# A change to a kernel

A Trainium2 kernel in raw Bass. Each change is traced through the code before it is run; then its result is given, and at the end why.

## The inputs

From the reference program:

~~~python
D_MODEL = 2048
BATCH = 1
SEQ = 256
DEPTH = 1
RMS_EPS = 1e-6
ROPE_THETA = 10000.0
MIX_WIDTH = D_MODEL
HG_WIDTH = MIX_WIDTH // 2
HG_DK = 128
HG_DV = 128
HG_HEADS = HG_WIDTH // HG_DV
HG_CHUNK = 64
NSA_WIDTH = MIX_WIDTH - HG_WIDTH
NSA_DH = 64
NSA_HEADS = NSA_WIDTH // NSA_DH
NSA_KV = 2
NSA_REP = NSA_HEADS // NSA_KV
CMP_LEN = 32
CMP_STRIDE = 16
CMP_HIDDEN = 256
SEL_LEN = 64
SEL_TOP = 16
WINDOW = 512
Q_BLOCK = 128
MEM_LEN = 256
X_HEADS = 4
X_DH = 128
D_FF = ((8 * D_MODEL // 3) + 255) // 256 * 256
IN_SIZES = (HG_HEADS * HG_DK, HG_HEADS * HG_DK, HG_WIDTH, HG_WIDTH,
            NSA_WIDTH,
            NSA_KV * NSA_DH, NSA_KV * NSA_DH,
            NSA_KV * NSA_DH, NSA_KV * NSA_DH,
            NSA_KV * NSA_DH, NSA_KV * NSA_DH,
            NSA_HEADS * 3)
D_IN = sum(IN_SIZES)
kernel_name = "hybrid_hgrn2_nsa_macaron_layer"
~~~

The reference program's inputs, by name, type and shape:

~~~text
x: float32 [1, 256, 2048]
mem: float32 [1, 256, 2048]
positions: int32 [1, 256]
ffn1_norm: float32 [1, 2048]
ffn1_w_gate: float32 [1, 2048, 5632]
ffn1_w_up: float32 [1, 2048, 5632]
ffn1_w_down: float32 [1, 5632, 2048]
mix_norm: float32 [1, 2048]
w_in: float32 [1, 2048, 5936]
hgrn_lb_logits: float32 [2, 1024]
hgrn_out_norm: float32 [1, 1024]
nsa_cmp_pe: float32 [1, 32, 64]
nsa_cmp_k_w1: float32 [1, 2048, 256]
nsa_cmp_k_w2: float32 [1, 256, 64]
nsa_cmp_v_w1: float32 [1, 2048, 256]
nsa_cmp_v_w2: float32 [1, 256, 64]
w_out: float32 [1, 2048, 2048]
xattn_norm: float32 [1, 2048]
mem_norm: float32 [1, 2048]
xattn_wq: float32 [1, 2048, 512]
xattn_wk: float32 [1, 2048, 512]
xattn_wv: float32 [1, 2048, 512]
xattn_wo: float32 [1, 512, 2048]
ffn2_norm: float32 [1, 2048]
ffn2_w_gate: float32 [1, 2048, 5632]
ffn2_w_up: float32 [1, 2048, 5632]
ffn2_w_down: float32 [1, 5632, 2048]
final_norm: float32 [2048]
~~~

## The kernel

This version passes the check below. Parts that the changes do not touch are left out, as marked.

~~~python
from contextlib import ExitStack
import concourse.bass as bass
from concourse import mybir
P = 128
F32 = mybir.dt.float32
F32R = mybir.dt.float32r
I32 = mybir.dt.int32
U8 = mybir.dt.uint8
ALU = mybir.AluOpType
ACT = mybir.ActivationFunctionType
AX_X = mybir.AxisListType.X
D = 2048
SEQ = 256
NT = SEQ // P
MEM = 256
EPS = 1e-6
D_FF = 5632
HG_HEADS, HG_D = 8, 128
HG_W = HG_HEADS * HG_D
NSA_HEADS, NSA_KV, DH = 16, 2, 64
REP = NSA_HEADS // NSA_KV
CMP_LEN, CMP_STRIDE, CMP_HIDDEN = 32, 16, 256
N_CMP = (SEQ - CMP_LEN) // CMP_STRIDE + 1
CPAD = 16
X_HEADS, X_DH = 4, 128
D_IN = 4 * HG_W + NSA_HEADS * DH + 6 * NSA_KV * DH + NSA_HEADS * 3
C_NSA = 4 * HG_W
C_KV = NSA_HEADS * DH
C_GATE = C_KV + 6 * NSA_KV * DH
W_NSA = C_GATE + NSA_HEADS * 3
W_Z = (W_NSA + 63) // 64 * 64
# ... lines 32 to 39 left out
SLOTS = 4
KD = D // P
KF = D_FF // P
U_G = KD // KT_U
# ... lines 44 to 46 left out
IN_GROUPS = ([(C_NSA + C_KV, NW), (C_NSA + C_KV + NW, D_IN - C_NSA - C_KV - NW),
# ... lines 48 to 94 left out
N_F1, N_MEM, N_MIX, N_XA, N_F2, N_FIN = range(6)
LEVELS = [1, 2, 4, 8, 16, 32, 64]
def layer_program(nc, a, c, out):
    with ExitStack() as ctx:
        def sem(name):
            return ctx.enter_context(nc.semaphore(name))
# ... lines 101 to 133 left out
        inv_f = put("inv_f", [P, DH // 2], F32)
# ... lines 135 to 137 left out
        sin_t = put("sin_t", [P, NT, DH // 2], F32)
        cos_t = put("cos_t", [P, NT, DH // 2], F32)
        ang = nc.alloc_sbuf_tensor_at("ang", [P, 4, NT, DH // 2], F32, offset=ang_at)
# ... lines 141 to 144 left out
        lb_w = put("lb_w", [P, 5, HG_HEADS], F32)
        w2 = put("w2", [P, 2, 2, DH], F32)
# ... lines 147 to 161 left out
        z_n = place("z_n", [P, NT, W_Z], 32768)
# ... lines 163 to 167 left out
        rtmp = place("rtmp", [P, 4, NSA_HEADS * DH // 2], o1 + 12288)
# ... lines 169 to 176 left out
        v_blk = place("v_blk", [P, NSA_KV, REP * DH], o2 + 3584)
# ... lines 178 to 186 left out
        probT = place("probT", [P, 2, 512], o1 + 20992)
# ... lines 188 to 196 left out
        fT = place_xt("fT", [P, HG_HEADS, SEQ])
        qfT = place_xt("qfT", [P, HG_HEADS, SEQ])
        kgT = place_xt("kgT", [P, HG_HEADS, SEQ])
        tots = {1: fT}
        for m in LEVELS[1:]:
            tots[m] = place_xt(f"tot{m}", [P, HG_HEADS, SEQ // m])
        hst = place("hst", [P, 4, NT, HG_HEADS], 88576)
        att = place("att", [P, HG_HEADS, NT, P], 0)
        att_x = place("att_x", [P, HG_HEADS, P], 8192)
        lvl_f32 = place("lvl_f32", [P, len(LEVELS), P // 2], 86016)
        lvl_mask = place("lvl_mask", [P, len(LEVELS), P // 2], 88064, U8)
# ... lines 208 to 216 left out
        psum = ctx.enter_context(nc.psum_tensor("psum", [P, 8, 512], F32))
# ... lines 218 to 241 left out
        x_loaded = [sem(f"x_loaded{i}") for i in range(4)]
# ... lines 243 to 281 left out
        p_ready = sem("p_ready")
        p_turned = sem("p_turned")
        pT_ready = sem("pT_ready")
        pv_done = sem("pv_done")
        o_hi = sem("o_hi")
        o_taken = sem("o_taken")
# ... lines 288 to 293 stand in the diff
        dg_done = sem("dg_done")
# ... lines 295 to 300 stand in the diff
        ho_done = sem("ho_done")
        ho_sq = sem("ho_sq")
        ho_gated = sem("ho_gated")
        ho_var = sem("ho_var")
        ho_std = sem("ho_std")
        g_silu = sem("g_silu")
        mix_ready = sem("mix_ready")
# ... lines 308 to 331 left out
        block = ctx.enter_context(nc.Block())
        def cols(w, j, c0, width):
            return w[KT_U * P * j:KT_U * P * (j + 1), c0:c0 + width].rearrange("(k p) n -> p k n", p=P)
        def dyn_cols(w, j, chunk):
            return w[KT_U * P * j:KT_U * P * (j + 1), bass.ts(chunk, NW)].rearrange("(k p) n -> p k n", p=P)
        @block.sync
        def _(sp):
# ... lines 339 to 352 left out
            def gate_up(u0, wg, wu, k0):
# ... lines 354 to 359 left out
                with sp.Fori(1, FF_CHUNKS) as ch:
                    for k, w in enumerate((wg, wu)):
                        for j in range(U_G):
                            kk = U_G * k + j
                            load(u0 + 2 * U_G * ch + kk, (u0 + kk) % SLOTS, dyn_cols(w, j, ch))
# ... lines 365 to 378 left out
            for i, (g, j) in enumerate(MID):
                if i == 2 * U_G:
                    sp.wait_ge(z_ready, 1)
                    sp.dma_start(lvl_f32[:], c["lvl_mask"]).then_inc(mask_loaded, 16)
# ... lines 383 to 402 left out
            sp.dma_start(fnorm[:], a["fn"].rearrange("(o n) -> o n", o=1).broadcast_to([P, D]))\
              .then_inc(fn_loaded, 16)
            down(U_DN2, a["d2"])
            for t in range(NT):
                rows = slice(t * P, (t + 1) * P)
                sp.wait_ge(out_ready, 2 * t + 1)
                sp.dma_start(out[rows, 0:C_ACT], x[:, t, 0:C_ACT]).then_inc(stored, 16)
                sp.wait_ge(out_scaled, t + 1)
                sp.dma_start(out[rows, C_ACT:D - NW], x[:, t, C_ACT:D - NW]).then_inc(stored, 16)
                sp.wait_ge(out_ready, 2 * t + 2)
                sp.dma_start(out[rows, D - NW:], hb[:, t, :]).then_inc(stored, 16)
            sp.wait_ge(stored, 16 * 6)
        @block.scalar
        def _(act):
# ... lines 417 to 421 left out
            def split(u, slot, turn_no, first=False):
# ... lines 423 to 425 left out
                nc.scalar.activation(w_hi[:, slot], w_raw[:, slot], ACT.Copy).then_inc(w_hi_ready, 1)
# ... lines 427 to 430 left out
            def fill(n):
                for _ in range(n):
                    step(U_IN + mid[0])
                    mid[0] += 1
            def take(b, pos, dst, kt, scale=None, junk=None):
                act.wait_ge(turned, b + 1)
                if scale is None:
                    nc.scalar.activation(dst[:, kt:kt + 4, :] if isinstance(kt, int) else dst[:, bass.ts(kt[0], 4), :],
                                         turn[pos], ACT.Copy).then_inc(turn_hi, 1)
                    return
                for j in range(4):
                    last = nc.scalar.activation(dst[:, kt + j, :], turn[pos][:, j, :], ACT.Copy,
                                                scale=vec[:, scale + j:scale + j + 1])
                last.then_inc(turn_hi, 1)
            def squares(src, norm, n):
                for t in range(NT):
                    last = nc.scalar.activation(sg[:, t, :], src[:, t, n * NW:(n + 1) * NW], ACT.Square,
                                                accum_out=ss[:, norm, t, n:n + 1])
                last.then_inc(sq_done, 1)
                sq[0] += 1
                act.wait_ge(sq_done, sq[0])
# ... lines 452 to 455 left out
            def load_x(n):
                act.dma_start(x[:, :, n * NW:(n + 1) * NW],
                              a["x"][:, n * NW:(n + 1) * NW].rearrange("(t p) n -> p t n", p=P))\
                   .then_inc(x_loaded[n], 16)
# ... lines 460 to 468 left out
            def split_cols(dst, kt, src, k0, scale, done, count=4):
                for j in range(count):
                    last = nc.scalar.activation(dst[:, kt + j, :], src[:, k0 + j, :], ACT.Copy,
                                                scale=vec[:, scale + j:scale + j + 1])
# ... lines 473 to 490 left out
            def ffn_up(u0, norm, b_h, b_x3, s_x3, base_c, base_x):
                def body(ch, first):
                    for k in range(2 if first and base_c else 0, 2 * U_G):
# ... lines 494 to 500 left out
                            take(b_h - 1 + ch, 0, ffT_hi, (ch - 1,))
                        if first and base_c and k in (2, 3, 5):
                            n = D_CHUNKS - 1 if k == 5 else k - 1
                            act.wait_ge(x_ready, base_x + n + 1)
                            squares(x, norm, n)
# ... lines 506 to 518 stand in the diff
                        if k == (U_G - 1 if base_c or not first else U_G + 5):
                            act.wait_ge(unit_done, u0 + 2 * U_G * ch + U_G)
                            if first:
                                if base_c:
                                    act.wait_ge(h_ready, base_c)
                            else:
# ... lines 525 to 528 left out
                            for t in range(NT):
                                last = nc.scalar.activation(sg[:, t, :], src[:, t, :], ACT.Silu,
                                                            scale=rstd[:, norm, t:t + 1])
# ... lines 532 to 535 left out
            def ffn_down(u0, norm, b_h, b_x, s_x, xr):
                for n in range(D_CHUNKS):
                    for k in range(U_D):
                        step(u0 + U_D * n + k)
                        if k == 4:
                            if n == 0:
                                take(b_h + FF_CHUNKS - 1, 0, ffT_hi, KF - 4)
                            elif b_x is not None:
                                take(b_x + n - 1, 0, xT_hi, 4 * (n - 1), s_x + 4 * (n - 1))
                        if b_x is not None:
# ... lines 546 to 549 left out
                            if (n, k) == (2, 10):
                                act.wait_ge(lb_exp, 1)
                                nc.scalar.activation(lb_w[:, 2:4, :], lb_w[:, 0:2, :], ACT.Exp).then_inc(lb_exp, 1)
# ... lines 553 to 556 left out
                    if b_x is None and n == D_CHUNKS - 1:
                        nc.scalar.activation(std[:, norm, :], rstd[:, N_F2, :], ACT.Sqrt)
                        for t in range(NT):
# ... lines 560 to 565 left out
                            nc.scalar.activation(x[:, t, C_ACT:D - NW], x[:, t, C_ACT:D - NW], ACT.Copy,
                                                 scale=rstd[:, norm, t:t + 1]).then_inc(out_scaled, 1)
                        return
                    act.wait_ge(x_ready, xr + n + 1)
                    squares(x, norm, n)
            ffn_up(U_GU1, N_F1, B_H1, None, None, 0, 0)
# ... lines 572 to 577 left out
            for t in range(NT):
                last = nc.scalar.activation(gate[:, t], z_n[:, t, C_GATE:W_NSA].rearrange("p (h b) -> p h b", b=3),
# ... lines 580 to 582 left out
            for b in range(2):
                act.wait_ge(q_turned, b + 1)
                nc.scalar.activation(qT[:, 4 * b:4 * b + 4, :], turn[b], ACT.Copy).then_inc(q_taken, 1)
            fill(FILL_Q)
            act.wait_ge(k_turned, 1)
            nc.scalar.activation(kT[:].rearrange("p b g s -> p (b g) s"), turn[0], ACT.Copy).then_inc(k_taken, 1)
            act.wait_ge(blk_ready, 1)
            nc.scalar.activation(blk_hi[:], blk[:], ACT.Copy).then_inc(blk_hi_ready, 1)
# ... lines 591 to 599 left out
            for t in range(NT):
                act.wait_ge(sc_ready, t + 1)
                nc.scalar.activation(pc[:, t, :], pc[:, t, :], ACT.Exp, scale=DH ** -0.5).then_inc(ec_ready, 1)
            fill(FILL_PC)
            act.wait_ge(pc_turned, 1)
            nc.scalar.activation(pcT[0:REP * N_CMP], psum[0:REP * N_CMP, 6, :].rearrange("p (t g s) -> p t g s", t=NT, g=2),
                                 ACT.Copy).then_inc(pcT_ready, 1)
            def width(i):
                return P if i < 8 else 2 * P
            def exps(i):
                t, h0 = i // 8, 2 * (i % 8)
                act.wait_ge(s_taken, i + 1)
                for hh in range(2):
                    for b in range(2):
                        w = width(i)
                        r = prob[i % 3][:, hh, b * w:(b + 1) * w]
                        last = nc.scalar.activation(r, r, ACT.Exp, scale=DH ** -0.5,
                                                    bias=mx[:, t, h0 + hh, b:b + 1],
                                                    accum_out=sm[:, t, h0 + hh, b:b + 1])
                last.then_inc(e_ready, 1)
            def takeT(m):
                act.wait_ge(p_turned, m + 1)
                if m >= 2:
                    act.wait_ge(pv_done, m - 1)
                w = 2 * width(m // 2)
                nc.scalar.activation(probT[:, m % 2, 0:w], psum[:, 6, 0:w], ACT.Copy).then_inc(pT_ready, 1)
            hg_at = [0]
            def recurrence_step():
                k = hg_at[0]
                hg_at[0] += 1
                if k == 0:
# ... lines 631 to 636 stand in the diff
                        nc.scalar.activation(qfT[:, 4 * b:4 * b + 4, :], hturn[b], ACT.Copy).then_inc(hq_taken, 1)
                elif k == 2:
                    act.wait_ge(z_ready, len(IN_GROUPS))
# ... lines 640 to 645 stand in the diff
                    step(U_OUT + out_at[0])
                    out_at[0] += 1
            def slot(q):
                if q < SLOTS_U:
                    fill(ITEM_UNITS[q])
                else:
                    out_fill(1)
            def take_o(k):
                t, g = k // 2, k % 2
                act.wait_ge(pv_done, REP * (k + 1))
                nc.scalar.activation(nsa_hi[:, 4 * g:4 * g + 4, t * P:(t + 1) * P],
                                     psum[:, 7, :].rearrange("p (j s) -> p j s", s=P), ACT.Copy).then_inc(o_hi, 1)
# ... lines 658 to 674 left out
            nc.scalar.activation(att_x[:].rearrange("p h s -> p (h s)"),
                                 psum[:, 6:8, :].rearrange("p b n -> p (b n)"), ACT.Copy).then_inc(cross_taken, 1)
            out_fill(1)
            for t in range(NT):
                act.wait_ge(ho_done, t + 1)
                nc.scalar.activation(fT[:, 4 * t:4 * t + 4, :].rearrange("p h s -> p (h s)"),
# ... lines 681 to 689 left out
            for i, n in enumerate(OUT_COLS):
# ... lines 691 to 696 left out
                if i < 2:
                    act.wait_ge(x_ready, 4 + i + 1)
                    squares(x, N_XA, n)
            for j in range(U_G):
                step(U_MEMK + j)
                if j in (1, 5):
                    act.wait_ge(x_ready, 7 + j // 4)
                    squares(x, N_XA, OUT_COLS[2 + j // 4])
# ... lines 705 to 708 left out
            for j in range(U_G):
                step(U_XQ + j)
                if j == 2:
                    act.wait_ge(turned, B_KX + 1)
                    nc.scalar.activation(kxT[:, 0:2, :], turn[0][:, 0:2, :], ACT.Copy).then_inc(turn_hi, 1)
# ... lines 714 to 716 left out
            nc.scalar.activation(qxT[:], turn[0], ACT.Copy).then_inc(qx_taken, 1)
            step(U_MEMV + 2)
            for h in range(X_HEADS):
                act.wait_ge(xm_ready, h + 1)
                for t in range(NT):
                    last = nc.scalar.activation(px[:, h, t, :], psum[:, 4 + h, t * MEM:(t + 1) * MEM], ACT.Exp,
                                                scale=X_DH ** -0.5, bias=xst[:, 0, h, t:t + 1],
# ... lines 724 to 727 left out
            for h in range(X_HEADS):
                act.wait_ge(xp_turned, h + 1)
                nc.scalar.activation(pxT[:, h].rearrange("p k s -> p (k s)"), psum[:, 4 + h, :], ACT.Copy)\
# ... lines 731 to 734 left out
            nc.scalar.activation(vx[:, 1, :], pair[0][:, 1, :], ACT.Copy, scale=rstd[:, N_MEM, 1:2]).then_inc(vx_ready, 1)
            step(U_MEMV + 7)
            for i in range(2):
                act.wait_ge(xo_done, i + 1)
                nc.scalar.activation(ffT_hi[:, OX + 2 * i:OX + 2 * i + 2, :], turn[0][:, 2 * i:2 * i + 2, :], ACT.Copy)\
# ... lines 740 to 748 left out
            squares(x, N_F2, 0)
# ... lines 750 to 755 left out
        @block.vector
        def _(dve):
# ... lines 758 to 770 left out
            def fill(n):
                for _ in range(n):
# ... lines 773 to 776 left out
                    if g != CMP and j == U_G - 1:
                        c0, width = IN_GROUPS[g]
                        dst, d0 = ((z_n, c0 - C_NSA) if c0 >= C_NSA else
                                   (z_ig, c0 - 2 * HG_W) if c0 >= 2 * HG_W else (z_qf, c0))
# ... lines 781 to 785 left out
            def take(b, pos, lo, klo, hi, khi, scale=None):
                dve.wait_ge(turn_hi, b + 1)
                if scale is None:
# ... lines 789 to 793 left out
                for j in range(4):
                    last = nc.vector.scalar_tensor_tensor(
                        out=lo[:, klo + j, :], in0=turn[pos][:, j, :], scalar=vec[:, scale + j:scale + j + 1],
                        in1=hi[:, khi + j, :].bitcast(F32), op0=ALU.mult, op1=ALU.subtract)
                last.then_inc(turn_lo, 1)
            def variance(norm, sq, done=None):
                dve.wait_ge(done or sq_done, sq)
                link(nc.vector.tensor_reduce(var[:, norm, :], ss[:, norm], AX_X, ALU.add))
                nc.vector.tensor_scalar(var[:, norm, :], var[:, norm, :], 1.0 / D, EPS, ALU.mult, ALU.add)\
# ... lines 803 to 807 left out
            def split_cols(lo, klo, src, k0, hi, khi, scale, done, count=4):
                for j in range(count):
                    last = nc.vector.scalar_tensor_tensor(
                        out=lo[:, klo + j, :], in0=src[:, k0 + j, :], scalar=vec[:, scale + j:scale + j + 1],
# ... lines 812 to 820 left out
            def lower_bound_args():
# ... lines 822 to 824 left out
                nc.vector.tensor_tensor(lb_w[:, 1, :], l1, lb_w[:, 4, :], ALU.subtract).then_inc(lb_exp, 1)
# ... lines 826 to 831 left out
            def trig_angles():
# ... lines 833 to 845 left out
                nc.vector.tensor_scalar(a2, a2, TWO_PI / 4, None, ALU.add).then_inc(trig_args, 1)
# ... lines 847 to 875 left out
            def residual(src, n, factor):
                for t in range(NT):
                    xc = x[:, t, n * NW:(n + 1) * NW]
                    last = nc.vector.scalar_tensor_tensor(out=xc, in0=src[:, t, :], scalar=factor, in1=xc,
                                                          op0=ALU.mult, op1=ALU.add)
                last.then_inc(x_ready, 1)
            def ffn_down(u0, b_h, b_x, s_x):
                for n in range(D_CHUNKS):
                    for k in range(U_D):
                        step(u0 + U_D * n + k)
                        if k == 4:
                            if n == 0:
                                take(b_h + FF_CHUNKS - 1, 0, ffT_lo, KF - 4, ffT_hi, KF - 4)
                            elif b_x is not None:
# ... lines 890 to 909 left out
            ffn_up(U_GU1, N_F1, B_H1, None, None, 0, 4)
# ... lines 911 to 918 left out
            for t in range(NT):
                qv = z_n[:, t, 0:C_KV].rearrange("p (h x d) -> p h x d", x=2, d=DH // 2)
                kv = z_n[:, t, C_KV:C_GATE].rearrange("p (a b g x d) -> p a b g x d", a=3, b=2, g=2, x=2)
                for part in range(4):
                    v, n = (qv, NSA_HEADS) if part == 0 else (kv[:, part - 1, 0], NSA_KV)
                    t1, t2 = v[:, :, 0, :], v[:, :, 1, :]
                    tmp = [rtmp[:, i, 0:n * DH // 2].rearrange("p (h d) -> p h d", d=DH // 2) for i in range(4)]
                    cosb = cos_t[:, t, :].unsqueeze(1).broadcast_to([P, n, DH // 2])
                    sinb = sin_t[:, t, :].unsqueeze(1).broadcast_to([P, n, DH // 2])
# ... lines 928 to 932 left out
                    link(nc.vector.tensor_tensor(t2, tmp[2], tmp[3], ALU.add))
# ... lines 934 to 940 left out
            for xg in range(4):
                for e in range(2):
                    last = nc.vector.tensor_tensor(
                        blk[:, 8 * e:8 * e + 8, xg * CPAD:xg * CPAD + N_CMP],
                        psum[:, 6, xg * P + 8 * e:xg * P + 8 * e + 8 * N_CMP].rearrange("p (n b) -> p b n", b=8),
                        pe_t[:, 8 * e:8 * e + 8].unsqueeze(2).broadcast_to([P, 8, N_CMP]), ALU.add)
# ... lines 947 to 955 left out
            for k in range(2):
                for g in range(NSA_KV):
                    last = nc.vector.tensor_copy(
                        hid_rep[:, k, g, :].rearrange("p (r n) -> p r n", n=N_CMP),
                        hid_ps[:, k, 32 + g * CPAD:32 + g * CPAD + N_CMP].unsqueeze(1).broadcast_to([P, REP, N_CMP]))
# ... lines 961 to 965 left out
            for g in range(NSA_KV):
                last = nc.vector.tensor_tensor(
                    v_blk[0:n_rows, g, :].rearrange("p (r d) -> p r d", d=DH),
                    psum[0:n_rows, 5, 64 + g * DH:64 + (g + 1) * DH].unsqueeze(1).broadcast_to([n_rows, REP, DH]),
                    diag_blk[0:n_rows, :].unsqueeze(2).broadcast_to([n_rows, REP, DH]), ALU.mult)
# ... lines 971 to 973 left out
            for t in range(NT):
# ... lines 975 to 978 left out
                link(nc.vector.tensor_tensor(
                    pc[:, t, :].rearrange("p (j e n) -> p e j n", e=2, n=N_CMP),
                    psum[:, 6:8, t * REP * N_CMP:(t + 1) * REP * N_CMP].rearrange("p e (j n) -> p e j n", n=N_CMP),
                    cmp_add[:, t, :].unsqueeze(1).unsqueeze(1).broadcast_to([P, 2, REP, N_CMP]), ALU.add))
                link(nc.vector.tensor_reduce(cm, p3, AX_X, ALU.max))
                nc.vector.tensor_tensor(p3, p3, cm.unsqueeze(2).broadcast_to(sh), ALU.subtract).then_inc(sc_ready, 1)
            for t in range(NT):
# ... lines 986 to 988 left out
                link(nc.vector.tensor_tensor(p3, p3, cmp_mul[:, t, :].unsqueeze(1).broadcast_to(sh), ALU.mult))
                link(nc.vector.tensor_reduce(cs, p3, AX_X, ALU.add))
# ... lines 991 to 993 left out
                nc.vector.tensor_tensor(p3, p3, cs.unsqueeze(2).broadcast_to(sh), ALU.mult).then_inc(pc_ready, 1)
            fill(FILL_PC)
            def maxima(i):
# ... lines 997 to 1001 left out
                for hh in range(2):
                    for b in range(2):
                        last = nc.vector.tensor_tensor_reduce(
                            out=prob[i % 3][:, hh, b * w:(b + 1) * w], in0=psum[:, 4 + hh, b * w:(b + 1) * w],
                            in1=causal[:, SEQ - w:SEQ], scale=1.0, scalar=-3e38, op0=ALU.add, op1=ALU.max,
                            accum_out=mx[:, t, h0 + hh, b:b + 1])
                link(last)
                nc.vector.tensor_scalar(mx[:, t, h0:h0 + 2, :], mx[:, t, h0:h0 + 2, :], -DH ** -0.5, None, ALU.mult)\
                  .then_inc(s_taken, 1)
            def weigh(i):
# ... lines 1012 to 1018 left out
                for hh in range(2):
                    for b in range(2):
                        p = prob[i % 3][:, hh, b * w:(b + 1) * w]
                        last = nc.vector.tensor_scalar(p, p, rc[:, t, h0 + hh, b:b + 1], None, ALU.mult)
# ... lines 1023 to 1031 left out
            def out_fill(n):
                for _ in range(n):
                    i = out_at[0]
                    out_at[0] += 1
                    if i < OUT_NSA and OUT_ORDER[i] in ((0, 7), (1, 7)):
                        c = OUT_ORDER[i][0]
                        dve.wait_ge(unit_done, U_OUT + i + 1)
                        for t in range(NT):
                            xc = x[:, t, c * NW:(c + 1) * NW]
                            last = nc.vector.tensor_tensor(xc, pair[c][:, t, :], xc, ALU.add)
                        last.then_inc(x_part, 1)
                    step(U_OUT + i)
            hg_at = [0]
            def recurrence_step():
                k = hg_at[0]
                hg_at[0] += 1
# ... lines 1048 to 1059 stand in the diff
                        dve.wait_ge(dg_done, b + 1)
                        nc.vector.tensor_tensor(att[:, 2 * b:2 * b + 2].rearrange("p h t s -> p (h t) s"),
                                                psum[:, 4 + b, :].rearrange("p (c s) -> p c s", s=P),
                                                ident[:].unsqueeze(1).broadcast_to([P, 4, P]), ALU.mult)\
                          .then_inc(dg_taken, 1)
                    for half in range(2):
                        hs = slice(4 * half, 4 * half + 4)
                        nc.vector.tensor_tensor(qfT[:, hs], qfT[:, hs], fT[:, hs], ALU.mult).then_inc(qk_ready, 1)
                    dve.wait_ge(mask_loaded, 16)
                    link(nc.vector.tensor_copy(lvl_mask[:], lvl_f32[:]))
                    return
                n = k - 3
                l, half = n // 2, n % 2
                m = LEVELS[l]
                hs = slice(4 * half, 4 * half + 4)
                dve.wait_ge(qk_ready, n + 1)
                dve.wait_ge(lv_done, n + 1)
                q4 = qfT[:, hs].rearrange("p h (b x m) -> p (h b) x m", x=2, m=m)
# ... lines 1078 to 1086 stand in the diff
                                        t4[:, :, 1].unsqueeze(2).broadcast_to([P, nb, m]),
# ... lines 1088 to 1098 stand in the diff
                else:
                    out_fill(1)
            for i in range(18):
                if i < 16:
                    maxima(i)
                slot(2 * i)
# ... lines 1105 to 1116 left out
            for t in range(NT):
                dve.wait_ge(ho_sq, t + 1)
                link(nc.vector.tensor_reduce(hst[:, 0, t, :], fT[:, 4 * t:4 * t + 4, :].rearrange("p h (x d) -> p (h x) d", x=2),
                                             AX_X, ALU.add))
                nc.vector.tensor_scalar(hst[:, 1, t], hst[:, 0, t], 1.0 / HG_D, EPS, ALU.mult, ALU.add).then_inc(ho_var, 1)
# ... lines 1122 to 1124 left out
            for t in range(NT):
# ... lines 1126 to 1129 left out
                last = nc.vector.tensor_tensor(o3v, o3v, hst[:, 3, t, :].unsqueeze(2).broadcast_to([P, HG_HEADS, HG_D]),
# ... lines 1131 to 1215 left out
            for t in range(NT):
# ... lines 1217 to 1219 left out
                nc.vector.scalar_tensor_tensor(out=xc, in0=pair[1][:, t, :], scalar=0.5, in1=xc,
                                               op0=ALU.mult, op1=ALU.add).then_inc(fin_ready, 1)
# ... lines 1222 to 1224 left out
                link(nc.vector.tensor_reduce(var[:, N_FIN, t:t + 1], ss[:, N_FIN, t, :], AX_X, ALU.add))
                nc.vector.tensor_scalar(var[:, N_FIN, t:t + 1], var[:, N_FIN, t:t + 1], 1.0 / D, EPS, ALU.mult, ALU.add)\
                  .then_inc(fin_var, 1)
                dve.wait_ge(fin_std, t + 1)
                nc.vector.reciprocal(r, std[:, N_FIN, t:t + 1]).then_inc(fin_rstd, 1)
                dve.wait_ge(fin_rstd, t + 1)
# ... lines 1231 to 1236 stand in the diff
                pe.wait_ge(w_lo_ready, u + 1)
                for kk in range(KT_U):
                    for t in range(NT):
                        ts = slice(t * P, (t + 1) * P)
                        passes = ((hi[:, khi + kk, ts], w_hi), (hi[:, khi + kk, ts], w_lo), (lo[:, klo + kk, ts], w_hi))
                        for n, (act_t, w) in enumerate(passes):
                            mm = nc.tensor.matmul(dst[:, t, 0:width], act_t, w[:, slot, kk, 0:width],
                                                  start=(first and kk == 0 and n == 0),
                                                  stop=(last and kk == KT_U - 1 and n == 2))
                mm.then_inc(unit_done, 1)
            def half_unit(u, k0, dst, t, last):
                if t == 0:
                    pe.wait_ge(w_lo_ready, u + 1)
                ts = slice(t * P, (t + 1) * P)
                for kk in range(KT_U):
                    passes = ((ffT_hi[:, k0 + kk, ts], w_hi), (ffT_hi[:, k0 + kk, ts], w_lo), (ffT_lo[:, k0 + kk, ts], w_hi))
                    for n, (act_t, w) in enumerate(passes):
                        mm = nc.tensor.matmul(dst[:, t, :], act_t, w[:, u % SLOTS, kk, :], start=False,
                                              stop=(last and kk == KT_U - 1 and n == 2))
                if last:
                    mm.then_inc(fin_done, 1)
# ... lines 1258 to 1266 left out
            def ffn_up(u0, b_x, b_h, b_x3, free_b, base_c):
                def body(ch, first):
                    for k in range(2 if first and base_c else 0, 2 * U_G):
# ... lines 1270 to 1273 left out
                            if b_x is not None:
                                pe.wait_ge(turn_lo, b_x + j // 2 + 1)
                        if not first:
                            if k == 0:
                                pe.wait_ge(gate_ready, base_c + ch)
                            if k == U_G:
# ... lines 1280 to 1286 stand in the diff
                        if k == 3:
                            if not first:
                                pe.wait_ge(h_ready, base_c + ch)
                                batch(b_h - 1 + ch, 0, lambda j, t: hb[:, t, j * P:(j + 1) * P], False)
                            elif b_x3 is not None:
                                pe.wait_ge(x_ready, 12)
# ... lines 1293 to 1296 left out
            def ffn_down(u0, b_h, b_x, base_c, xr):
                for n in range(D_CHUNKS):
                    for k in range(U_D):
# ... lines 1300 to 1308 left out
                        if b_x is None and n == D_CHUNKS - 1 and k >= U_D - SLOTS:
                            half_unit(u, 2 * k, pair[n % 2], 0, k == U_D - 1)
                            continue
                        unit(u, u % SLOTS, ffT_hi, 2 * k, ffT_lo, 2 * k, pair[n % 2], NW, k == 0, k == U_D - 1)
                        if k == 3:
# ... lines 1314 to 1316 left out
                            elif b_x is not None:
# ... lines 1318 to 1322 left out
            def fill(n):
                for _ in range(n):
# ... lines 1325 to 1327 left out
                    if g == CMP:
# ... lines 1329 to 1331 left out
                        for kk in range(KT_U):
                            for n_, (tok, w) in enumerate(((blk_hi, w_hi), (blk_hi, w_lo), (blk_lo, w_hi))):
                                mm = nc.tensor.matmul(psum[0:66, 0, :], tok[:, 2 * j + kk, :], w[:, u % SLOTS, kk, :],
                                                      start=(j == 0 and kk == 0 and n_ == 0),
                                                      stop=(j == U_G - 1 and kk == KT_U - 1 and n_ == 2))
                        mm.then_inc(unit_done, 1)
                        continue
# ... lines 1339 to 1355 left out
            for b in range(2):
                for j in range(4):
                    for t in range(NT):
                        tr = nc.tensor.transpose(turn[b][:, j, t * P:(t + 1) * P],
                                                 z_n[:, t, (4 * b + j) * P:(4 * b + j + 1) * P], ident[:])
# ... lines 1361 to 1363 left out
            for b in range(2):
                for g in range(NSA_KV):
                    for t in range(NT):
                        k0 = C_KV + 256 * (b + 1) + g * DH
                        for half in range(2):
                            mm = nc.tensor.matmul(turn[0][half * DH:(half + 1) * DH, 2 * b + g, t * P:(t + 1) * P],
                                                  z_n[:, t, k0:k0 + DH], ident[:], start=True, stop=True)
            mm.then_inc(k_turned, 1)
            pe.wait_ge(q_taken, 2)
            for xk in range(2):
                for g in range(NSA_KV):
                    for t in range(NT):
                        for par in range(2):
                            c0 = (2 * xk + g) * P + t * (P // 2)
                            k0 = C_KV + xk * 128 + g * DH
                            mm = nc.tensor.matmul(psum[par * DH:(par + 1) * DH, 6, c0:c0 + P // 2],
                                                  z_n[:, t, k0:k0 + DH], ident[:, par::2], start=True, stop=True)
            mm.then_inc(tok_turned, 1)
# ... lines 1382 to 1392 left out
            for half in range(2):
                for k in range(2):
                    nc.tensor.matmul(psum[half * DH:(half + 1) * DH, 5, 0:32], w2[:, 0, k, :], hidT[:, k, 0:32],
                                     start=(k == 0), stop=(k == 1))
            for g in range(NSA_KV):
                for k in range(2):
                    mm = nc.tensor.matmul(psum[0:REP * N_CMP, 5, 64 + g * DH:64 + (g + 1) * DH], hid_rep[:, k, g, :],
                                          w2[:, 1, k, :], start=(k == 0), stop=(k == 1))
            mm.then_inc(kvc_done, 1)
            fill(FILL_SC)
            pe.wait_ge(kvc_ready, 1)
            for t in range(NT):
                for h in range(NSA_HEADS):
                    r = slice((h % 2) * DH, (h % 2 + 1) * DH)
                    c0 = (t * REP + h // 2) * N_CMP
                    mm = nc.tensor.matmul(psum[:, 6 + h % 2, c0:c0 + N_CMP], qT[r, h // 2, t * P:(t + 1) * P],
                                          kcT[r, (h // REP) * CPAD:(h // REP) * CPAD + N_CMP], start=True, stop=True)
                mm.then_inc(sc_done, 1)
# ... lines 1411 to 1418 left out
            def scores(i):
# ... lines 1420 to 1423 left out
                for hh in range(2):
                    h = h0 + hh
                    r = slice((h % 2) * DH, (h % 2 + 1) * DH)
                    for b in range(2):
                        mm = nc.tensor.matmul(psum[:, 4 + hh, b * w:(b + 1) * w], qT[r, h // 2, t * P:(t + 1) * P],
                                              kT[r, b, h // REP, 0:w], start=True, stop=True)
                mm.then_inc(s_done, 1)
            def turn_p(m):
                i, hh = m // 2, m % 2
                w = P if i < 8 else 2 * P
                pe.wait_ge(p_ready, i + 1)
                if m == 0:
                    pe.wait_ge(pcT_ready, 1)
                else:
                    pe.wait_ge(pT_ready, m)
# ... lines 1439 to 1451 stand in the diff
                    for j in range(REP // 2):
# ... lines 1453 to 1466 stand in the diff
                hg_at[0] += 1
                if k == 0:
                    pe.wait_ge(z_ready, len(IN_GROUPS))
                if k < 2:
                    for b in range(2):
                        if k == 1:
                            pe.wait_ge(f_sig, b + 1)
                        if k == 0 and b == 1:
                            pe.wait_ge(o_taken, 4)
                        for j in range(4):
                            for t in range(NT):
                                c0 = (HG_W if k == 0 else 0) + (4 * b + j) * HG_D
                                tr = nc.tensor.transpose(hturn[b][:, j, t * P:(t + 1) * P],
                                                         z_qf[:, t, c0:c0 + HG_D], ident[:])
# ... lines 1481 to 1489 stand in the diff
                                mm = nc.tensor.matmul(psum[:, 4 + b, (2 * hh + t) * P:(2 * hh + t + 1) * P],
                                                      kgT[:, h, ts], qfT[:, h, ts], start=True, stop=True)
                        mm.then_inc(dg_done, 1)
                    return
                n = k - 3
                half, m = n % 2, LEVELS[n // 2]
                pe.wait_ge(qk_ready, n + 1)
                if n < 4:
                    pe.wait_ge(dg_taken, n + 1)
                else:
                    pe.wait_ge(lv_taken, n - 3)
# ... lines 1501 to 1510 stand in the diff
                for _ in range(n):
                    i = out_at[0]
                    c, j = OUT_ORDER[i]
                    u = U_OUT + i
                    out_at[0] += 1
                    if i < OUT_NSA:
# ... lines 1517 to 1524 left out
                        continue
# ... lines 1526 to 1533 left out
                else:
                    out_fill(1)
            for i in range(18):
                if i < 16:
                    scores(i)
                slot(2 * i)
# ... lines 1540 to 1551 stand in the diff
                    out_fill(1)
            pe.wait_ge(qk_ready, 2 * len(LEVELS) + 2)
            pe.wait_ge(lv_taken, 2 * len(LEVELS) - 2)
            for h in range(HG_HEADS):
                mm = nc.tensor.matmul(psum[:, 6 + h // 4, (h % 4) * P:(h % 4 + 1) * P], kgT[:, h, 0:P],
                                      qfT[:, h, P:SEQ], start=True, stop=True)
            mm.then_inc(cross_done, 1)
            out_fill(1)
            pe.wait_ge(lv_taken, 2 * len(LEVELS))
            for t in range(NT):
                if t:
                    pe.wait_ge(cross_taken, 1)
                for h in range(HG_HEADS):
                    dst = psum[:, 4 + 2 * t + h // 4, (h % 4) * P:(h % 4 + 1) * P]
                    vs = slice(h * HG_D, (h + 1) * HG_D)
                    mm = nc.tensor.matmul(dst, att[:, h, t, :], z_ig[:, t, vs], start=True, stop=(t == 0))
                    if t == 1:
                        mm = nc.tensor.matmul(dst, att_x[:, h, :], z_ig[:, 0, vs], start=False, stop=True)
                mm.then_inc(ho_done, 1)
# ... lines 1571 to 1613 left out
            for h in range(X_HEADS):
                for t in range(NT):
                    mm = nc.tensor.matmul(psum[:, 4 + h, t * MEM:(t + 1) * MEM], qxT[:, h, t * P:(t + 1) * P],
                                          kxT[:, h, :], start=True, stop=True)
                mm.then_inc(xs_done, 1)
# ... lines 1619 to 1631 left out
            for h in range(X_HEADS):
                pe.wait_ge(xpT_ready, max(h + 1, 2))
                for k in range(MEM // P):
                    mm = nc.tensor.matmul(turn[0][:, h, :], vx[:, k, h * X_DH:(h + 1) * X_DH], pxT[:, h, k, :],
                                          start=(k == 0), stop=(k == 1))
                if h % 2:
                    mm.then_inc(xo_done, 1)
            for i, (n, j) in enumerate(XO_GATE):
                u = U_XO + i
                if n == GATE2:
# ... lines 1642 to 1647 left out
                    continue
# ... lines 1649 to 1652 left out
                elif n >= 2 and j == 0:
# ... lines 1654 to 1663 left out
def constants():
# ... lines 1665 to 1670 left out
    masks = np.zeros((P, len(LEVELS), P // 2), np.float32)
    for l, m in enumerate(LEVELS):
# ... lines 1673 to 1676 left out
    half = DH // 2
    inv = 10000.0 ** (-np.arange(half, dtype=np.float64) / half)
    return {
        "ident": np.eye(P, dtype=np.float32),
        "inv_f": np.broadcast_to(inv.astype(np.float32), (P, half)).copy(),
# ... lines 1682 to 1685 left out
        "lvl_mask": masks,
# ... lines 1687 to 1720 left out
~~~

## The check

Each version is built for the chip and then run in the instruction-level simulator with its race detector on. The run must end, and the outputs must be finite and agree with the reference within bounds. A version can fail by a data race, a semaphore race, a deadlock, NaN or inf, wrong values, a read of memory that it has not written, or a refusal by the build. The simulator fills memory that was never written with NaN and refuses most reads of bytes that still belong to an earlier tile.

## Change 1, to the kernel above

~~~diff
--- before.py
+++ after.py
@@ -288,6 +288,7 @@
         x_part = sem("x_part")
         f_turned = sem("f_turned")
         f_sig = sem("f_sig")
+        f_late = sem("f_late")
         hq_turned = sem("hq_turned")
         hq_taken = sem("hq_taken")
         kf_ready = sem("kf_ready")
@@ -295,6 +296,7 @@
         dg_taken = sem("dg_taken")
         qk_ready = sem("qk_ready")
         lv_done = sem("lv_done")
+        tot_ready = sem("tot_ready")
         lv_taken = sem("lv_taken")
         cross_done = sem("cross_done")
         cross_taken = sem("cross_taken")
@@ -506,13 +508,13 @@
                             if k == 5:
                                 root(norm)
                         if first and not base_c:
-                            if k in (2, 3, 4, 5):
-                                load_x(k - 2)
-                            if k == 6:
+                            if k in (2, 4, 6, 8):
+                                load_x(k // 2 - 1)
+                            if k == 10:
                                 load_tables()
-                            if k in (8, 9, 10, 11):
-                                act.wait_ge(x_loaded[k - 8], 16)
-                                squares(x, N_F1, k - 8)
+                            if k in (6, 8, 10, 12):
+                                act.wait_ge(x_loaded[k // 2 - 3], 16)
+                                squares(x, N_F1, k // 2 - 3)
                             if k == 13:
                                 root(norm)
                                 act.wait_ge(rstd_ready, norm + 1)
@@ -631,6 +633,11 @@
                     for b in range(2):
                         act.wait_ge(f_turned, b + 1)
                         nc.scalar.activation(fT[:, 4 * b:4 * b + 4, :], hturn[b], ACT.Sigmoid).then_inc(f_sig, 1)
+                    act.wait_ge(f_sig, 2)
+                    for h in range(4, HG_HEADS):
+                        last = nc.scalar.activation(fT[:, h, :], fT[:, h, :], ACT.Identity,
+                                                    scale=lb_w[:, 1, h:h + 1], bias=lb_w[:, 0, h:h + 1])
+                    last.then_inc(f_late, 1)
                 elif k == 1:
                     for b in range(2):
                         act.wait_ge(hq_turned, b + 1)
@@ -640,6 +647,13 @@
                     for t in range(NT):
                         last = nc.scalar.activation(z_ig[:, t, HG_W:], z_ig[:, t, HG_W:], ACT.Silu)
                     last.then_inc(g_silu, 1)
+                elif k >= 15:
+                    n, half = k - 3, (k - 3) % 2
+                    act.wait_ge(dg_taken, 4)
+                    act.wait_ge(lv_done, n + 1)
+                    nc.scalar.activation(att[0:P // 2, 4 * half:4 * half + 4, :, P // 2:P].rearrange("p h t s -> p (h t) s"),
+                                         psum[0:P // 2, 4 + n % 4, :].rearrange("p (c s) -> p c s", s=P // 2),
+                                         ACT.Copy).then_inc(lv_taken, 1)
             out_at = [0]
             def out_fill(n):
                 for _ in range(n):
@@ -1048,12 +1062,16 @@
                 if k == 0:
                     return
                 if k == 1:
-                    dve.wait_ge(f_sig, 2)
-                    for h in range(HG_HEADS):
+                    dve.wait_ge(f_sig, 1)
+                    for h in range(4):
                         last = nc.vector.tensor_scalar(fT[:, h, :], fT[:, h, :], lb_w[:, 1, h:h + 1],
                                                        lb_w[:, 0, h:h + 1], ALU.mult, ALU.add)
                     link(last)
-                    nc.vector.tensor_scalar(kgT[:], fT[:], -1.0, 1.0, ALU.mult, ALU.add).then_inc(kf_ready, 1)
+                    for half in range(2):
+                        hs = slice(4 * half, 4 * half + 4)
+                        if half:
+                            dve.wait_ge(f_late, 1)
+                        nc.vector.tensor_scalar(kgT[:, hs], fT[:, hs], -1.0, 1.0, ALU.mult, ALU.add).then_inc(kf_ready, 1)
                     return
                 if k == 2:
                     for b in range(4):
@@ -1078,9 +1096,8 @@
                 k4 = kgT[:, hs].rearrange("p h (b x m) -> p (h b) x m", x=2, m=m)
                 t4 = tots[m][:, hs].rearrange("p h (b x) -> p (h b) x", x=2)
                 nb = HG_HEADS // 2 * SEQ // (2 * m)
-                if m < LEVELS[-1]:
-                    nc.vector.tensor_tensor(tots[2 * m][:, hs].rearrange("p h b -> p (h b)"),
-                                            t4[:, :, 0], t4[:, :, 1], ALU.mult)
+                if l:
+                    dve.wait_ge(tot_ready, n - 1)
                 nc.vector.tensor_tensor(q4[:, :, 1, :], q4[:, :, 1, :],
                                         t4[:, :, 0].unsqueeze(2).broadcast_to([P, nb, m]), ALU.mult)
                 nc.vector.tensor_tensor(k4[:, :, 0, :], k4[:, :, 0, :],
@@ -1088,11 +1105,16 @@
                                         ALU.mult).then_inc(qk_ready, 1)
                 if l:
                     dve.wait_ge(lv_taken, n - 1)
-                a5 = att[:, hs].rearrange("p h t (b x m) -> p (h t) b x m", x=2, m=m)
-                m4 = lvl_mask[:, l, :].rearrange("p (b m) -> p b m", m=m).unsqueeze(1)
-                nc.vector.copy_predicated(
-                    a5[:, :, :, 1, :], m4.broadcast_to([P, 8, P // (2 * m), m]),
-                    psum[:, 4 + n % 4, :].rearrange("p (c b m) -> p c b m", c=8, m=m)).then_inc(lv_taken, 1)
+                if m == P // 2:
+                    return
+                for s in range(2):
+                    rows, qs = slice(s * P // 2, (s + 1) * P // 2), slice(s * P // 4, (s + 1) * P // 4)
+                    a6 = att[rows, hs].rearrange("p h t (s b x m) -> p (h t) s b x m", s=2, x=2, m=m)
+                    m4 = lvl_mask[rows, l, qs].rearrange("p (b m) -> p b m", m=m).unsqueeze(1)
+                    last = nc.vector.copy_predicated(
+                        a6[:, :, s, :, 1, :], m4.broadcast_to([P // 2, 8, P // (4 * m), m]),
+                        psum[rows, 4 + n % 4, 0:2 * P].rearrange("p (c b m) -> p c b m", c=8, m=m))
+                last.then_inc(lv_taken, 1)
             def slot(q):
                 if q < SLOTS_U:
                     fill(ITEM_UNITS[q])
@@ -1231,6 +1253,18 @@
                 nc.vector.tensor_scalar(x[:, t, 0:C_ACT], x[:, t, 0:C_ACT], r, None, ALU.mult).then_inc(out_ready, 1)
                 dve.wait_ge(fin_row, t + 1)
                 nc.vector.tensor_scalar(hb[:, t, :], hb[:, t, :], r, None, ALU.mult).then_inc(out_ready, 1)
+        @block.gpsimd
+        def _(pool):
+            for n in range(2 * len(LEVELS) - 2):
+                m = LEVELS[n // 2]
+                hs = slice(4 * (n % 2), 4 * (n % 2) + 4)
+                t4 = tots[m][:, hs].rearrange("p h (b x) -> p (h b) x", x=2)
+                if n < 2:
+                    pool.wait_ge(kf_ready, n + 1)
+                else:
+                    pool.wait_ge(tot_ready, n - 1)
+                nc.gpsimd.tensor_tensor(tots[2 * m][:, hs].rearrange("p h b -> p (h b)"),
+                                        t4[:, :, 0], t4[:, :, 1], ALU.mult).then_inc(tot_ready, 1)
         @block.tensor
         def _(pe):
             def unit(u, slot, hi, khi, lo, klo, dst, width, first, last):
@@ -1280,7 +1314,7 @@
                                 pe.wait_ge(h_ready, base_c + ch)
                         elif b_x is not None and k == U_G:
                             pe.wait_ge(*free_b)
-                        elif k == U_G:
+                        elif k == 2 * U_G - 1:
                             pe.wait_ge(ident_loaded, 16)
                         unit(u0 + 2 * U_G * ch + k, (u0 + k) % SLOTS, xT_hi, 2 * j, xT_lo, 2 * j,
                              gate2 if first and base_c and g == 0 else pair[g], NW, j == 0, j == U_G - 1)
@@ -1439,13 +1473,12 @@
                 for k in range(2 * w // P):
                     tr = nc.tensor.transpose(psum[:, 6, k * P:(k + 1) * P], prob[i % 3][:, hh, k * P:(k + 1) * P], ident[:])
                 tr.then_inc(p_turned, 1)
-            def values(m):
-                i, hh = m // 2, m % 2
-                t, h = i // 8, 2 * (i % 8) + hh
+            def values(i):
+                t, h = i // 8, 2 * (i % 8)
                 g, r = h // REP, h % REP
                 nk = 1 if t == 0 else 2
                 k = 2 * t + g
-                pe.wait_ge(pT_ready, m + 1)
+                pe.wait_ge(pT_ready, 2 * i + 2)
                 if r == 0:
                     if k:
                         pe.wait_ge(o_taken, k)
@@ -1453,14 +1486,15 @@
                         nc.tensor.matmul(psum[:, 7, j * P:(j + 1) * P], v_blk[0:REP * N_CMP, g, j * P:(j + 1) * P],
                                          pcT[0:REP * N_CMP, t, g, :], start=(j == 0), stop=False,
                                          skip_group_check=True)
-                half = slice((r % 2) * DH, (r % 2 + 1) * DH)
                 for b in range(2):
                     for kk in range(nk):
-                        c0 = C_KV + 256 * (b + 1) + 128 + g * DH
-                        mm = nc.tensor.matmul(psum[half, 7, (r // 2) * P:(r // 2 + 1) * P], z_n[:, kk, c0:c0 + DH],
-                                              probT[:, m % 2, (b * nk + kk) * P:(b * nk + kk + 1) * P], start=False,
-                                              stop=(b == 1 and kk == nk - 1), skip_group_check=True)
-                mm.then_inc(pv_done, 1)
+                        for hh in range(2):
+                            c0 = C_KV + 256 * (b + 1) + 128 + g * DH
+                            mm = nc.tensor.matmul(psum[hh * DH:(hh + 1) * DH, 7, (r // 2) * P:(r // 2 + 1) * P],
+                                                  z_n[:, kk, c0:c0 + DH],
+                                                  probT[:, hh, (b * nk + kk) * P:(b * nk + kk + 1) * P], start=False,
+                                                  stop=(b == 1 and kk == nk - 1), skip_group_check=True)
+                mm.then_inc(pv_done, 2)
             hg_at = [0]
             def recurrence_step():
                 k = hg_at[0]
@@ -1481,9 +1515,10 @@
                         tr.then_inc(f_turned if k == 0 else hq_turned, 1)
                     return
                 if k == 2:
-                    pe.wait_ge(kf_ready, 1)
                     pe.wait_ge(hq_taken, 2)
                     for b in range(4):
+                        if b % 2 == 0:
+                            pe.wait_ge(kf_ready, b // 2 + 1)
                         for hh in range(2):
                             for t in range(NT):
                                 h, ts = 2 * b + hh, slice(t * P, (t + 1) * P)
@@ -1501,10 +1536,17 @@
                 for hh in range(4):
                     h = 4 * half + hh
                     for t in range(NT):
-                        q_late = qfT[:, h, t * P:(t + 1) * P].rearrange("p (b x m) -> p b x m", x=2, m=m)[:, :, 1, :]
-                        c0 = (2 * hh + t) * (P // 2)
-                        mm = nc.tensor.matmul(psum[:, 4 + n % 4, c0:c0 + P // 2].rearrange("p (b m) -> p b m", m=m),
-                                              kgT[:, h, t * P:(t + 1) * P], q_late, start=True, stop=True)
+                        if m == P // 2:
+                            c0 = (2 * hh + t) * m
+                            mm = nc.tensor.matmul(psum[0:m, 4 + n % 4, c0:c0 + m], kgT[:, h, t * P:t * P + m],
+                                                  qfT[:, h, t * P + m:(t + 1) * P], start=True, stop=True)
+                            continue
+                        for s in range(2):
+                            r0, c0 = t * P + s * P // 2, (2 * hh + t) * (P // 4)
+                            q_late = qfT[:, h, r0:r0 + P // 2].rearrange("p (b x m) -> p b x m", x=2, m=m)[:, :, 1, :]
+                            mm = nc.tensor.matmul(
+                                psum[s * P // 2:(s + 1) * P // 2, 4 + n % 4, c0:c0 + P // 4].rearrange("p (b m) -> p b m", m=m),
+                                kgT[:, h, r0:r0 + P // 2], q_late, start=True, stop=True)
                 mm.then_inc(lv_done, 1)
             out_at = [0]
             def out_fill(n):
@@ -1540,12 +1582,11 @@
                 if i >= 2:
                     turn_p(2 * i - 4)
                     if i > 2:
-                        values(2 * i - 5)
+                        values(i - 3)
                 slot(2 * i + 1)
                 if i >= 2:
                     turn_p(2 * i - 3)
-                    values(2 * i - 4)
-            values(31)
+            values(15)
             for k in range(HG_STEPS):
                 recurrence_step()
                 if k in HG_FILL:
~~~

### Trace

1. Hunks in order.
   - Semaphores `f_late` and `tot_ready` are added.
   - ACT FFN1 schedule: `load_x` at k=2,4,6,8, `load_tables` at 10, `squares` at 6,8,10,12.
   - ACT step 0 scales `fT` heads 4–7 and increments `f_late`.
   - ACT steps k>=15 copy PSUM bank 4+n%4 into `att` and increment `lv_taken`.
   - DVE step 1 scales heads 0–3 only; `kf_ready` becomes two increments.
   - DVE level steps lose the `tots` product and gain a `tot_ready` wait; `copy_predicated` is split into two 64-row halves and returns early at m=64.
   - A new GpSimd block builds `tots[2..64]`.
   - The PE `ident_loaded` wait moves from k=8 to k=15.
   - `values` takes a head pair and increments `pv_done` by 2.
   - PE step 2 waits on `kf_ready` per half; level matmuls are halved; the loop calls of `values` change.

2. FFN1 schedule. At k=6 ACT issues `load_x(2)`, then waits `x_loaded[0]`, issued at k=2. At k=12 it waits `x_loaded[3]`, issued at k=8. Each load precedes its wait, and `root` remains at 13. Does an ident read precede k=15? The printed FFN1 transposes are under `if not first`, k==3, after chunk 0. Whether DVE waits for the tables in chunk 0 is in left-out lines and stays undecided.

3. `fT` scaling. ACT waits `f_sig` 2, then writes heads 4–7 with the same `lb_w` columns as DVE used. `lb_w` was finished by DVE in FFN1, and ACT gets here through `f_turned`, after PE waited for all of `z_ready`. DVE waits `f_late` 1 before `kgT` half 1, and PE waits `kf_ready` 2 before b=2. DVE's step 2 reads of `fT` follow the same wait. Both halves have a writer and a wait.

4. GpSimd. n=0 waits `kf_ready` 1, reads `tots[1]=fT` heads 0–3 and writes `tots[2]`. n=2 waits `tot_ready` 1; n=11 waits 10, reads `tots[32]` and writes `tots[64]`. DVE n=2 waits 1, and n=13 waits 12, exactly pool's twelfth increment. All operands are in SBUF, which GpSimd may access. Could the earlier writes hit live xT data? `kf_ready` follows `f_turned`, which follows every `z_ready`; `fT` and `kgT` in the same pool of space are already written then. ACT's later reuse of `fT` is behind `ho_done`, behind DVE n=3, which waited for pool n=1.

5. `values`. At i=3 PE runs turn_p(2), then values(0) with `pT_ready` 2, then turn_p(3). ACT takeT(2) waits `pv_done` 1, and values(0) supplies 2; takeT(3) waits 2. At middle i=10, values(7) waits `pT_ready` 16, from takeT(15), turned at i=9. At i=17: turn_p(30), values(14), turn_p(31), then values(15) waiting 32. takeT(31) needs 30, which values(14) supplies. There is no circular wait. `take_o(0)` needs 8, given by values(3) at i=6, the same iteration where head 7 finished before. The v_blk matmul with start clears the whole bank over all 128 partitions, and the later pair uses start=False in separate partition halves. Accumulation is sound by the Trainium skill page on PSUM, since only the first matmul clears the bits.

6. Level geometry. For m=32, s=1: keys r0=t*128+64, output rows 64:128, columns 32 per (hh,t), 8·32=256. DVE reads `0:2*P`=256 with c=8; mask columns 32:64. They match. For m=64: output is [64,64] at c0=(2hh+t)·64, 512 columns in all. ACT views them as c=8, s=64 and writes `att[0:64, ..., 64:128]`. All keys there precede all queries, so no mask is needed. The lower-left remainder keeps zeros from the diagonal product, ordered by `dg_taken` 4. The DVE halves at m<=32 write rows 0:64 below column 64 and rows 64:128 from column 64, disjoint from ACT's area.

7. `lv_taken`. Before, DVE alone incremented it, 14 times. Now DVE increments for n=0..11 and ACT for n=12,13. ACT's waits are `dg_taken` 4 and `lv_done` n+1. Can ACT's first increment overtake DVE's last ones? PE n=12 waits `qk_ready` 13, which is two from step 2 plus eleven from n=0..10. It also waits `lv_taken` 9. DVE raises `qk_ready` for n=10 before its copy of n=10. So PE n=12 can finish and give `lv_done` 13 while DVE's copies n=10 and n=11 are still ahead. ACT's increment for n=12 is therefore unordered with DVE's eleventh and twelfth.

8. Who consumes the ambiguity? PE n=13 waits `qk_ready` 14 first, so the DVE products of n=11 are done, and the copies up to n=10 stand before them. Bank 5, last read at n=9, is free if DVE finishes in queue order; the Trainium skill calls its queue strict FIFO. The cross matmuls wait `qk_ready` 16, after DVE's copy n=11 in the same queue, so banks 6 and 7 are likewise free. Final `lv_taken` 14 needs every increment. The data therefore looks intact.

9. The waits themselves remain. DVE n=12 executes `dve.wait_ge(lv_taken, n - 1)`, threshold 11, before `if m == P // 2: return`. DVE copies n=10 and n=11 may be unfinished, and ACT's increment for n=12 may already have arrived. Values 9 or 10 plus ACT's one can bring the count to 11 in place of DVE's n=10. DVE n=13 waits 12, which DVE's n=11 or ACT's n=12 can complete. No line puts ACT behind `lv_taken` 12. This is a wait that increments of two engines can meet, even though no data hangs on it.

10. DVE K/Q products at n=12 wait `lv_done` 13, after PE read them. ACT's read of bank 4 follows `lv_done` 13, and PE rewrites bank 4 only after `lv_taken` 14. No bank conflict is found. Whether ACT's loop calls all steps is in left-out lines; the final wait of 14 needs it.

11. Weighing: geometry, the GpSimd chain and `values` close. The open fault is `lv_taken` shared by DVE and ACT with unordered increments, met by the DVE waits at n=12 and n=13. The values would probably be right, so the forecast is a semaphore race in the detector, with moderate confidence.

Verdict before the run: it fails with a semaphore race (chance of passing: 38 in 100).

### Result

The version failed with a semaphore race.

~~~text
SemaphoreRace: DVE (I-4289) waits for semaphore $192 lv_taken >= 11, which can be met by DVE (I-4271) (incremented it to 11) and also by Activation (I-2264) (incremented it to 13): on hardware the wait may pass after either.
~~~

## Trying a fix

Steps 7 and 9 found it: DVE's n=12 wait for `lv_taken` >= 11 should be met by its n=10 copy (I-4271); ACT's n=12 copy (I-2264), the thirteenth increment, can substitute. ACT must increment only after all twelve DVE increments, which also covers DVE's n=13 wait.

~~~diff
--- before.py
+++ after.py
@@ -651,4 +651,5 @@
                     n, half = k - 3, (k - 3) % 2
                     act.wait_ge(dg_taken, 4)
+                    act.wait_ge(lv_taken, n)
                     act.wait_ge(lv_done, n + 1)
                     nc.scalar.activation(att[0:P // 2, 4 * half:4 * half + 4, :, P // 2:P].rearrange("p h t s -> p (h t) s"),
~~~

ACT n=12 now waits for 12 and n=13 for 13, so its increments follow those counted by DVE's waits for 11 and 12 and PE's cross wait for 12. DVE's twelfth increment needs `lv_done` 12 and no ACT level copy, so no circular wait is visible in printed lines. A race or wrong value first hidden, perhaps in the GpSimd chain or the moved table wait, remains the main risk. Chance of passing: 82 in 100.

The patched version passed the check.

The pass bears out the order given to ACT's two copies, though it was not run on a chip and no run tested the other hunks alone. The patch cures the fault. It gives up the overlap of ACT's n=12 copy with DVE's n=10 and n=11 copies. ACT's n=13 wait for 13 only adds its own n=12 increment. DVE's waits at n=12 and n=13 still stand before the early return and guard no copy.

## Why change 1 failed

For a wait for at least a count, an increment that it did not count is safe when ordered after the wait or after the increments that it counted. That is a settled rule of the check. Before the change DVE alone incremented `lv_taken`, in queue order, so every threshold had one meaning.

On a chip, harm is unlikely (not run). DVE copies nothing after the blamed waits, the old final wait for 14 needed every increment, and the bank reuse is also behind later DVE `qk_ready` increments.

The trace in hindsight. Step 7 found the unordered increments and step 9 named the exact wait, DVE at n=12 with threshold 11.

Step 9 is false in "Values 9 or 10 plus ACT's one can bring the count to 11": 9 plus 1 is 10, so only 10 plus one works.

The pass of the patched version settles, for the checker, the moved `ident_loaded` wait, the `values` pairing, the GpSimd chain and the level geometry. It also settles whether ACT reaches n=12 and n=13, since PE still waits for `lv_taken` 14 and DVE supplies only twelve. Step 2 had left to left-out lines whether DVE waits for the tables in chunk 0, and step 10 whether ACT's loop calls all steps.

To carry over. When part of a loop's work moves to another engine but keeps its completion semaphore, check every intermediate threshold for increments of both engines that nothing orders, including waits placed before an early return.
